# A change to a kernel

A Trainium2 kernel in Tile. Each change is traced through the code before it is run; then its result is given, and at the end why.

## The inputs

From the reference program:

~~~python
D_MODEL = 1024
BATCH = 1
SEQ = 2048
DEPTH = 1
MIX_WIDTH = D_MODEL
SB_WIDTH = D_MODEL // 2
SB_HEADS = 8
SB_HEAD_DIM = SB_WIDTH // SB_HEADS
POOL_WIDTH = MIX_WIDTH - SB_WIDTH
POOL_WINDOWS = (2, 4, 8, 16)
POOL_GROUPS = len(POOL_WINDOWS)
POOL_GROUP_DIM = POOL_WIDTH // POOL_GROUPS
IN_WIDTH = 3 * SB_WIDTH + POOL_WIDTH
D_FF = -(-8 * D_MODEL // (3 * 256)) * 256
Q_BLOCK = 128
N_MOD = 6
EPS = 1e-6
kernel_name = "hybrid_stickbreak_pool_block"
_drawn_inputs = setup_inputs
def setup_inputs(seed: int = 0) -> dict:
    key = jax.random.key(seed)
    ks = jax.random.split(key, 16)
    f32 = jnp.float32
    def nrm(k, shape, fan_in):
        return jax.random.normal(k, shape, f32) * fan_in ** -0.5
    def gain(k):
        return 1.0 + 0.05 * jax.random.normal(k, (DEPTH, D_MODEL), f32)
    return {
        "x": jax.random.normal(ks[0], (BATCH, SEQ, D_MODEL), f32),
        "c": jax.random.normal(ks[1], (BATCH, D_MODEL), f32),
        "w_cond": nrm(ks[2], (DEPTH, D_MODEL, N_MOD * D_MODEL), D_MODEL),
        "b_cond": 0.01 * jax.random.normal(ks[3], (DEPTH, N_MOD * D_MODEL), f32),
        "g_mix_pre": gain(ks[4]),
        "g_mix_post": gain(ks[5]),
        "w_in": nrm(ks[6], (DEPTH, D_MODEL, IN_WIDTH), D_MODEL),
        "w_pool": nrm(ks[7], (DEPTH, POOL_GROUPS, POOL_GROUP_DIM, POOL_GROUP_DIM), POOL_GROUP_DIM),
        "pool_scale": 1.0 + 0.1 * jax.random.normal(ks[8], (DEPTH, POOL_WIDTH), f32),
        "w_out": nrm(ks[9], (DEPTH, MIX_WIDTH, D_MODEL), MIX_WIDTH),
        "g_ffn_pre": gain(ks[10]),
        "g_ffn_post": gain(ks[11]),
        "w_gate": nrm(ks[12], (DEPTH, D_MODEL, D_FF), D_MODEL),
        "w_up": nrm(ks[13], (DEPTH, D_MODEL, D_FF), D_MODEL),
        "w_down": nrm(ks[14], (DEPTH, D_FF, D_MODEL), D_FF),
    }
def setup_inputs(seed=0):
    import zlib
    import numpy as np
    out = dict(_drawn_inputs(seed))
    spreads = {}
    factors = {'b_cond': 3.724}
    for name, (base, spread) in spreads.items():
        noise = np.random.default_rng([zlib.crc32(name.encode()), seed]).standard_normal(out[name].shape)
        drawn = base * np.exp(spread * noise) if base else spread * noise
        out[name] = __import__('jax').numpy.asarray(drawn.astype(out[name].dtype))
    for name, factor in factors.items():
        out[name] = (out[name] * factor).astype(out[name].dtype)
    return out
~~~

## The kernel

This version passes the check below. Parts that the changes do not touch are left out, as marked.

~~~python
import itertools
from contextlib import ExitStack
import concourse.bass as bass
import concourse.tile as tile
from concourse import mybir
from concourse.masks import make_identity
from concourse._compat import with_exitstack
F32 = mybir.dt.float32
F32R = mybir.dt.float32r
BF16 = mybir.dt.bfloat16
AF = mybir.ActivationFunctionType
ALU = mybir.AluOpType
ET = mybir.EngineType
PSUM = bass.MemoryType.PSUM
DRAM = bass.MemoryType.DRAM
P = 128
S = 2048
D = 1024
KC = D // P
HK = KC // 2
HEADS = 8
DH = 64
SBW = 512
NG = 4
DFF = 2816
NF = DFF // P
TB = 512
NTB = S // TB
NT = S // P
# ... lines 30 to 36 stand in the diff
LOAD_AT = (-20, -8)
SPLIT_AT = ((-14, -11, -8, -5), (-8, -6, -4, -2))
@with_exitstack
def block_kernel(ctx, tc, x, c, w_cond, b_cond, g_mix_pre, g_mix_post, w_in, w_pool,
                 pool_scale, w_out, g_ffn_pre, g_ffn_post, w_gate, w_up, w_down, out):
    nc = tc.nc
    xf = x[0]
    of = out[0]
# ... lines 45 to 47 left out
    def raw(ap):
        return ap.bitcast(F32)
    def split(hi, lo, src, low=nc.vector):
        nc.scalar.copy(hi, src)
        low.tensor_tensor(lo, src, raw(hi), ALU.subtract)
    def rows(w):
        return w.rearrange("(kc p) n -> p kc n", p=P)
    def mm3(ps, terms, first=True, last=True):
        n = len(terms)
        for i, ((lh, ll), (rh, rl)) in enumerate(terms):
            nc.tensor.matmul(ps, lh, rh, start=first and i == 0, stop=False)
            nc.tensor.matmul(ps, lh, rl, start=False, stop=False)
            nc.tensor.matmul(ps, ll, rh, start=False, stop=last and i == n - 1)
    def open_pool(stack, name, bufs=1, side=None):
        kw = {"side": side} if side else {}
        return stack.enter_context(tc.tile_pool(name=name, bufs=bufs, reuse_waits="tile", **kw))
    dram = ctx.enter_context(tc.tile_pool(name="dram", bufs=1, space=DRAM))
    const = ctx.enter_context(tc.tile_pool(name="const", bufs=1))
    def dt(name, shape):
        return dram.tile(shape, F32, tag=name, name=name)
    qd = [[dt(f"qd{i}_{tb}", [2, P, TB]) for tb in range(NTB)] for i in range(4)]
    kd = [[dt(f"kd{i}_{tb}", [2, P, TB]) for tb in range(NTB)] for i in range(4)]
    vd = [dt(f"vd{i}", [TB, HEADS, P]) for i in range(NTB)]
    mtd = [dt(f"mtd{i}", [KC, P, TB]) for i in range(NTB)]
    mld = [dt(f"mld{i}", [HK, P, TB]) for i in range(NTB)]
    x1d = [dt(f"x1d{i}", [P, D]) for i in range(NT)]
    h2d = [dt(f"h2d{i}", [P, KC, P]) for i in range(NT)]
    ga = [{n: dt(f"ga{sb}{n}", [P, NF // 2, TB]) for n in ("a11", "a12", "s1", "s2", "s3", "s4", "a22")} for sb in range(2)]
    f0d = [dt(f"f0d{i}", [P, TB]) for i in range(NT // 2)]
    lated = {n: [dt(f"late{n}{i}", [P, 4, P]) for i in range(4)] for n in ("t1", "t4")}
    td = {n: dt(f"td{n}", [P, NF // 2, TB]) for n in ("t1", "t2", "t3", "t4")}
# ... lines 79 to 81 left out
    ident = const.tile([P, P], F32, tag="ident", name="ident")
    make_identity(nc, ident)
# ... lines 84 to 87 left out
    def ft(tag, name, shape=(P, TB)):
        return fx.tile(list(shape), F32, tag=tag, bufs=FT[tag], name=name)
    def rstd_of(pool, ss, name):
        v = pool.tile([P, 1], F32, tag="rs_v", bufs=2, name=f"{name}_v")
        nc.vector.tensor_scalar(v, ss, 1.0 / D, EPS, ALU.mult, ALU.add)
# ... lines 93 to 95 left out
    def modulated_t(pool, new_ps, xs, a, b, name):
        for half in range(2):
            pt = new_ps(f"{name}_pt{half}")
            for j in range(4):
                kc = 4 * half + j
                nc.tensor.transpose(pt[:, j * P:(j + 1) * P], xs[:, kc * P:(kc + 1) * P], ident)
            h32 = ft("tr", f"{name}_h{half}", (P, 4, P)) if pool is fx else pool.tile([P, 4, P], F32, tag="h32", bufs=4, name=f"{name}_h{half}")
            for j in range(4):
                kc = 4 * half + j
                if half:
                    nc.scalar.activation(h32[:, j, :], pt[:, j * P:(j + 1) * P], AF.Identity,
                                         bias=b[:, kc:kc + 1], scale=a[:, kc:kc + 1])
                else:
                    nc.vector.tensor_scalar(h32[:, j, :], pt[:, j * P:(j + 1) * P],
                                            a[:, kc:kc + 1], b[:, kc:kc + 1], ALU.mult, ALU.add)
            yield slice(4 * half, 4 * half + 4), h32
    ph1 = ExitStack()
    order = ExitStack()
    order.enter_context(tc.manual_schedule(engines={ET.PE, ET.Activation, ET.DVE, ET.Pool}))
    psp = ctx.enter_context(tc.tile_pool(name="ps1", bufs=2, space=PSUM, reuse_waits="tile"))
    c1 = open_pool(ph1, "c1")
    wst = open_pool(ph1, "wst", bufs=2)
# ... lines 118 to 139 left out
    halo = [c1.tile([P, 16], F32, tag=f"halo{g}", name=f"halo{g}") for g in range(NG)]
    hts = ExitStack()
    wsp = open_pool(hts, "wsp", bufs=2, side="right")
    ha = open_pool(hts, "ha", side="right")
    hb = open_pool(hts, "hb", side="right")
# ... lines 145 to 177 left out
        ps = t_ps(f"cp{part}").rearrange("p (c n) -> p c n", n=64)
# ... lines 179 to 185 left out
        hi, lo = (tokp.tile([P, D], F32R, tag=tag, name=f"gs{part}{tag}") for tag in ("xt", "xs"))
# ... lines 187 to 189 left out
        for _ in range(4):
# ... lines 191 to 220 left out
        for _ in range(1 if part in (2, 5) else 4):
# ... lines 222 to 228 left out
    def rest_of_cond():
        end = iter(())
        for part in (3, 4, 2, 5):
# ... lines 232 to 237 left out
            end = cond_end(part, acc)
        for _ in end:
            yield
    def normed_rows(tb, j, xs=None, xt=None):
        t0 = tb * TB + j * P
        if xt is None:
            xt = tokp.tile([P, D], F32, tag="xt", name=f"xt{tb}_{j}")
# ... lines 245 to 249 left out
        else:
            nc.scalar.activation(xt, xs, AF.Square, accum_out=ss)
            xt = xs
# ... lines 253 to 257 left out
    def tokens(tb, k, cols=slice(0, TB)):
# ... lines 259 to 264 left out
        ht[tb] = (pool.tile([P, KC, TB], F32R, tag="hi", name=f"hth{tb}"),
                  pool.tile([P, KC, TB], F32R, tag="lo", name=f"htl{tb}"))
    def put_tokens(tb, j, xs):
        hi, lo = ht[tb]
        cols = slice(j * P, (j + 1) * P)
        for kcs, h32 in modulated_t(tokp, t_ps, xs, mods["am"], mods["bm"], f"x{tb}_{j}"):
            eng = nc.gpsimd if kcs.start == 0 else nc.vector
            def low(h=hi[:, kcs, cols], l=lo[:, kcs, cols], src=h32, eng=eng):
                nc.scalar.copy(h, src)
                eng.tensor_tensor(l, src, raw(h), ALU.subtract)
            lows.append(low)
# ... lines 276 to 288 left out
    def store_qk(tb, ps, dst, name):
        pool, tag, bufs = (tokp, "e", 2) if tb < 2 else (wst, "e", 1)
        both = pool.tile([P, 2, TB], F32R, tag=tag, bufs=bufs, name=f"{name}_{tb}")
        split(both[:, 0], both[:, 1], ps)
        nc.sync.dma_start(dst[tb].rearrange("l p t -> p l t"), raw(both))
    def pool_ops(tb, ps, g):
# ... lines 295 to 299 left out
        def take():
            if m is None:
                nc.scalar.copy(u[:, 16:], ps)
            else:
                nc.scalar.mul(u[:, 16:], ps, 1.0 / win)
                nc.scalar.copy(m, ps)
            if tb == 2:
                nc.scalar.mul(u[:, 0:16], halo[g], 1.0 / win)
            else:
                nc.gpsimd.tensor_copy(u[:, 0:16], halo[g])
            nc.gpsimd.tensor_copy(halo[g], u[:, TB:TB + 16])
        yield take
        prev, step, ahead, n = u, 1, 1, 0
        while step < win:
            cur = up.tile([P, 16 + TB], F32, tag=f"us{n % 2}", name=f"us{g}_{tb}_{step}")
            yield lambda: (nc.gpsimd if attending else nc.vector).tensor_tensor(cur[:, ahead:], prev[:, ahead:],
                                                  prev[:, ahead - step:16 + TB - step], ALU.add)
            prev, step, ahead, n = cur, 2 * step, ahead + 2 * step, n + 1
        if m is None:
            m = up.tile([P, TB], F32, tag="um", name=f"um{g}_{tb}")
        def mean():
# ... lines 321 to 324 left out
            nc.vector.scalar_tensor_tensor(m, prev[:, 16:], 1.0 / win, u[:, 16:], ALU.mult, ALU.subtract)
            if tb == 0:
                first = up.tile([P, 16], F32, tag="uf", name=f"uf{g}")
                nc.vector.tensor_tensor(first[:, 0:win], prev[:, 16:16 + win], rcnt[:, 0:win], ALU.mult)
                nc.vector.tensor_tensor(m[:, 0:win], first[:, 0:win], u[:, 16:16 + win], ALU.subtract)
# ... lines 330 to 332 left out
    attending = False
# ... lines 334 to 344 left out
    def chunk_load(chunk, th, pair=None, w32=None):
        kind, m = chunk
        nm = f"w{kind}{m}_{th}"
        if w32 is None:
            w32 = wst.tile([P, KC, P], F32, tag="w32", name=f"{nm}_32")
        n0 = base[kind] + m * P
        nc.sync.dma_start(w32, rows(w_in)[:, :, n0:n0 + P])
        return (w32, *(pair or (wsp.tile([P, KC, P], F32R, tag="wh", name=f"{nm}_h"),
                                wsp.tile([P, KC, P], F32R, tag="wl", name=f"{nm}_l"))))
    def chunk_split(c, part):
        ks = slice(2 * part, 2 * part + 2)
        split(c[1][:, ks, :], c[2][:, ks, :], c[0][:, ks, :], nc.gpsimd)
    def pieces(th, chunks, tasks, loaded):
        loaded = dict(enumerate(loaded))
        todo = {}
        for n in {n: 0 for n, _ in tasks if n not in loaded}:
            at = KC * [n for n, _ in tasks].index(n)
            todo.setdefault(at + LOAD_AT[th], []).append((n, None))
# ... lines 363 to 367 left out
        for i, (n, tb) in enumerate(tasks):
            kind, m = chunks[n]
            ps = mm_ps(f"{kind}{m}_{tb}", attending)
            for k in range(KC):
# ... lines 372 to 375 left out
                mm3(ps, [((w[1][:, k, :], w[2][:, k, :]), tokens(tb, k))],
                    first=k == 0, last=k == KC - 1)
# ... lines 378 to 388 left out
    def take_chunk(chunk, tb, ps):
        kind, m = chunk
        if kind == "u":
            ops = pool_ops(tb, ps, m)
# ... lines 393 to 396 left out
    def v_pieces(wvs, pool):
        for tb in (1, 0, 2, 3):
            for j in range(4):
                ps = mm_ps(f"v{tb}_{j}")
                cols = slice(j * P, (j + 1) * P)
                for k in range(KC):
                    mm3(ps, [(tokens(tb, k, cols), (wvs[0][:, k, :], wvs[1][:, k, :]))],
                        first=k == 0, last=k == KC - 1)
# ... lines 405 to 417 left out
        for n, _ in enumerate(main):
# ... lines 419 to 422 left out
        for ops, _, _ in sides:
# ... lines 424 to 427 left out
    early = [hb.tile([P, 4, D], F32, tag=tag, name=f"early_{tag}") for tag in ("hi", "lo")]
# ... lines 429 to 431 left out
    turned = hc.tile([P, KC, TB], F32, tag="hi", name="turned")
    wcs = hc.tile([P, 4, 2, TB], F32, tag="lo", name="wcs")
# ... lines 434 to 442 left out
    halves = [slice(half * TB, (half + 1) * TB) for half in range(2)]
# ... lines 444 to 472 left out
        ps = t_ps(f"am_columns{half}").rearrange("p (c n) -> p c n", n=64)
# ... lines 474 to 486 left out
        hi, lo = tokens(tb, kc)
        a, b = mods["am"][:, kc:kc + 1], mods["bm"][:, kc:kc + 1]
        h32 = tokp.tile([P, TB], F32, tag="h32", bufs=4, name=f"h{tb}_{kc}")
        nc.scalar.activation(hi, src, AF.Identity, bias=b, scale=a)
# ... lines 491 to 506 left out
        if (n, tb) not in first_ps:
            first_ps[n, tb] = first_banks.get((n, tb), z_ps)(f"first{n}_{tb}")
        ps = first_ps[n, tb]
# ... lines 510 to 527 left out
    raws = hb.tile([P, 4, D], F32, tag="hi", name="raws")
    sums.append(psum("z0", 1, "am1"))
    def early_chunk(n):
        loaded.append(chunk_load(chunks[n], 0, [tokp.tile([P, KC, P], F32R, tag=("xs", "xt")[n - 2], name=f"early{n}{l}") for l in "hl"],
# ... lines 532 to 565 left out
    for scale in scales:
# ... lines 567 to 573 left out
    spare = hc.tile([P, 4, D], F32, tag="hi", name="spare")
    rest = rest_of_cond()
    for scale in scales:
# ... lines 577 to 582 left out
    ht[1] = [hb.tile([P, 2, HK, TB], F32R, tag="hi", name="ht1a"), hc.tile([P, 2, HK, TB], F32R, tag="lo", name="ht1b")]
# ... lines 584 to 615 left out
    def v_weight_ops():
        condst.close()
        pool = open_pool(pro, "wv", bufs=2, side="right")
        wvs.extend((pool, pool.tile([P, KC, SBW], F32R, tag="wvh", bufs=1, name="wvh"),
                    pool.tile([P, KC, SBW], F32R, tag="wvl", bufs=1, name="wvl")))
        for j in range(4):
            cols = slice(j * P, (j + 1) * P)
# ... lines 623 to 625 left out
            for part in range(4):
                ks = slice(2 * part, 2 * part + 2)
# ... lines 628 to 632 left out
    def pool_map_ops():
# ... lines 634 to 637 left out
        for g in range(NG):
            wp.append([pool.tile([P, P], F32R, tag=f"wp{n}{g}", bufs=1, name=f"wp{n}{g}") for n in "hl"])
            pt = t_ps(f"wpt{g}")
            nc.tensor.transpose(pt[:, 0:P], p32[:, g], ident)
            nc.vector.tensor_scalar_mul(p32[:, g], pt[:, 0:P], colv[:, 64 + g:65 + g])
            yield
            split(*wp[g], p32[:, g])
            yield
    def out_weight_ops():
        w32 = hc.tile([P, KC, TB], F32, tag="hi", name="wo32")
        parts = hc.tile([P, 2, 4, TB], F32R, tag="lo", name="wo_parts")
        jobs = [(k, half) for k in (4, 5, 6, 7, 0, 1, 2, 3) for half in range(2)]
        def load(i):
            k, half = jobs[i]
            nc.sync.dma_start(w32[:, i % KC], w_out[k * P:(k + 1) * P, half * TB:(half + 1) * TB])
        def store(i):
            k, half = jobs[i]
            for l in range(2):
                nc.sync.dma_start(wod[k][l][:, half * TB:(half + 1) * TB], raw(parts[:, l, i % 4]))
        for i in range(4):
            load(i)
        for _ in range(4):
            yield
        pss = {}
        for i in range(len(jobs) + 1):
            if i < len(jobs):
                split(parts[:, 0, i % 4], parts[:, 1, i % 4], w32[:, i % KC], (nc.gpsimd, nc.vector)[i % 2])
                if jobs[i][0] < 4:
                    store(i)
            if i + 4 < len(jobs):
                load(i + 4)
            yield
            if i in pss:
                split(parts[:, 0, (i - 2) % 4], parts[:, 1, (i - 2) % 4], pss[i])
                store(i - 2)
                yield
            if i and jobs[i - 1][0] >= 4:
                pss[i + 1] = av_ps(f"wf{i}")
                mm3(pss[i + 1], [(wp[jobs[i - 1][0] - 4], (parts[:, 0, (i - 1) % 4], parts[:, 1, (i - 1) % 4]))])
                yield
    wp = []
    first_filler = chunk_load(("q", 0), 1)
    def first_filler_ops():
        for part in range(4):
            chunk_split(first_filler, part)
            yield
    weave(v_pieces(wvs[1:], wvs[0]), [(token_ops(2), 30, 3), (token_ops(3), 62, 3), (pool_map_ops(), 2, 2), (out_weight_ops(), 34, 2), (first_filler_ops(), 20, 4)])
    drain_small()
    pro.close()
    att = open_pool(ph1, "att", bufs=2)
    qkp = open_pool(ph1, "qk", bufs=2)
    kv = {}
    def block_loads(h, tb):
        hp, j = h // 2, h % 2
        r = slice(j * DH, (j + 1) * DH)
        kt = qkp.tile([P, TB], F32R, tag="kt", bufs=6, name=f"kt{h}_{tb}")
        vt = att.tile([P, 4, P], F32R, tag="vt", bufs=7, name=f"vt{h}_{tb}")
        kv[h, tb] = kt, vt
        qt = qkp.tile([P, 2, TB], F32R, tag="qt", name=f"qt{h}_{tb}")
        for l in range(2):
            half = slice(l * DH, (l + 1) * DH)
            nc.sync.dma_start(raw(qt[half]), qd[hp][tb][:, r, :].rearrange("l d t -> d l t"))
            nc.sync.dma_start(raw(kt[half]), kd[hp][tb][l, r, :])
        nc.sync.dma_start(raw(vt), vd[tb][:, h, :].rearrange("(b p) e -> p b e", p=P))
        return qt
    qts, carries, avs, wss = {}, {}, {}, {}
    scans, run = [], {}
    def weights_step(u, i, group):
        h, tb, sc = u
        kt, qt = kv[h, sc][0], qts[h, tb]
        L = (i + 1) * P if sc == tb else TB
        low = (sc - group[-1]) * TB
        nm = f"{h}_{tb}_{sc}_{i}"
        z = z_ps(f"z{nm}")
# ... lines 712 to 725 stand in the diff
        diag = group[0] == tb
        N = parts[0][2] + parts[0][3]
        carry = carries.pop(i, None)
        if carry is None:
            nc.gpsimd.memset(pr[:, N:N + 1], 0.0)
        else:
            nc.gpsimd.tensor_copy(pr[:, N:N + 1], carry)
        nc.vector.tensor_tensor_scan(pr[:, 0:N][:, ::-1], pr[:, 0:N][:, ::-1], begin[:, 2 * TB - N:][:, ::-1],
                                     zero if carry is None else carry, ALU.mult, ALU.max if diag else ALU.bypass)
# ... lines 735 to 742 stand in the diff
        i0 = b if sc == tb else 0
        lo0 = i0 * P
        nm = f"{h}_{tb}_{sc}_{b}"
        wt = t_ps(f"wt{nm}")
        for i in range(i0, 4):
            nc.tensor.transpose(wt[:, i * P:(i + 1) * P], wss[u][i][:, b * P:(b + 1) * P], ident)
        wh = att.tile([P, TB], F32R, tag="wth", bufs=4, name=f"wth{nm}")
        wl = att.tile([P, TB], F32R, tag="wtl", bufs=4, name=f"wtl{nm}")
        split(wh[:, lo0:], wl[:, lo0:], wt[:, lo0:])
        return wh, wl, lo0
    def values_step(u, b, wh, wl, lo0):
        h, tb, sc = u
        hp, j = h // 2, h % 2
        first = sc == tb and b == 0
        last = sc == 0 and b == 3
        if first:
            avs[h, tb] = av_ps(f"av{h}_{tb}")
        av = avs[h, tb]
        vb = kv[h, sc][1][:, b, :]
        nc.tensor.matmul(av[:, lo0:], vb, wh[:, lo0:], start=first, stop=False)
        nc.tensor.matmul(av[:, lo0:], vb, wl[:, lo0:], start=False, stop=last)
        if last:
            end = (h, tb) == (HEADS - 1, NTB - 1)
            o1 = (up if end else wsp).tile([P, TB], F32, tag="um" if end else "o1", bufs=1, name=f"o1_{h}_{tb}")
            nc.scalar.copy(o1, av)
            for part, dst in enumerate((mtd, mld)):
                (nc.scalar if end else nc.sync).dma_start(dst[tb][hp, j * DH:(j + 1) * DH, :], o1[part * DH:(part + 1) * DH])
    def unit_loads(u):
        h, tb, sc = u
        if sc == tb:
# ... lines 773 to 777 left out
    def fillers():
        yield from pieces(1, chunks, tasks, [first_filler])
        while small or urgent:
            run_small()
            yield
    tasks = [(n, tb) for n in range(len(chunks) - 2) for tb in (2, 3)]
    tasks += [(n, tb) for tb in (2, 3) for n in (len(chunks) - 2, len(chunks) - 1)]
    fill = fillers()
    N_PIECES = 9 * 2 * len(chunks) + 10
    units = [(h, tb, sc) for h in range(HEADS) for tb in range(NTB) for sc in range(tb, -1, -1)]
    area = [2.5 if tb == sc else 4.0 for _, tb, sc in units]
    groups = [(h, tb, g) for h in range(HEADS) for tb in range(NTB)
              for g in ([(2,), (1, 0)] if tb == 2 else [(sc, sc - 1) if sc else (sc,) for sc in range(tb, -1, -2)])]
    wo, wo_next = [], 0
    HB_FREE = N_PIECES - 10 - 18 + 1
    END = 78
    START = 34
    for _ in range(START):
        next(fill)
    taken = START
    attending = True
    begin = psum("z2", 1, "begin")
    nc.vector.memset(begin, 0.0)
    begin = begin.bitcast(BF16)
    ident16 = att.tile([P, P], BF16, tag="ident16", bufs=1, name="ident16")
    nc.vector.tensor_copy(ident16, ident)
    nc.tensor.transpose(begin[:, 2 * TB - P:], ident16, ident16)
    z_ps, t_ps, av_ps, mm_only = bank_cycle(*('z0', 'z1')), bank_cycle(*('w0', 'w1', 'a1')), bank_cycle(*('a0',)), bank_cycle(*('mm',))
    steps = [((h, tb, sc), i, g) for h, tb, g in groups for i in range(4) for sc in g]
    turns = [((h, tb, sc), b) for h, tb, g in groups for sc in g for b in range(4)]
    def wo_load():
        nonlocal wo_next
        for l in range(2):
            nc.sync.dma_start(raw(wo[wo_next][l]), wod[wo_next][l])
        wo_next += 1
    SEQUENCE = [sb * NT // 2 + half * 4 + i for sb in range(2) for i in range(4) for half in range(2)]
    mixed = {}
    f_ps = bank_cycle("z0", "z1", "z2", "mm", "w0", "w1", "a0", "a1")
    def mix_load(T):
        tb, cols = T // 4, slice((T % 4) * P, (T % 4 + 1) * P)
        m32 = (wst if T in SEQUENCE[:2] else op0).tile([P, KC, P], F32, tag="w32", name=f"m32_{T}")
        nc.sync.dma_start(m32, mtd[tb][:, :, cols].rearrange("k p t -> p k t"))
        if T in SEQUENCE[:2]:
            if not l32s:
                both = wst.tile([P, 2, TB], F32R, tag="e", bufs=1, name="l32s")
                l32s.extend(raw(both[:, n]).rearrange("p (k t) -> p k t", k=HK) for n in range(2))
# ... lines 824 to 828 left out
    def mix_add(T, m32, l32):
        nc.gpsimd.tensor_tensor(m32[:, 0:HK], m32[:, 0:HK], l32, ALU.add)
        return T, m32
    def mix_split(T, m32):
        mh = wsp.tile([P, KC, P], F32R, tag="wh", name=f"mh_{T}")
        ml = wsp.tile([P, KC, P], F32R, tag="wl", name=f"ml_{T}")
        for half in range(2):
            ks = slice(4 * half, 4 * half + 4)
            split(mh[:, ks], ml[:, ks], m32[:, ks])
        return T, mh, ml
    def mix_products(T, mh, ml):
        pss = []
        for nh in range(2):
            cs2 = slice(nh * TB, (nh + 1) * TB)
            pss.append(f_ps(f"mix{T}_{nh}"))
            for k in range(KC):
                mm3(pss[nh], [((mh[:, k, :], ml[:, k, :]), (wo[k][0][:, cs2], wo[k][1][:, cs2]))],
                    first=k == 0, last=k == KC - 1)
                yield
        mixed[T] = pss
    FIRST_LOADS = (len(steps) - 14, len(steps) - 10)
    FIRST_SPLITS = (len(steps) - 3, len(steps) + 2)
    FIRST_ADDS = (len(steps) - 6, len(steps) - 1)
    PER_STEP = 3
    firsts, products, l32s = [], [], []
    def mix_pieces(count):
        while products and count:
            if next(products[0], 0) == 0:
                products.pop(0)
            else:
                count -= 1
    waiting = []
    spent = 0.0
    for n in range(len(steps) + OFF):
        begun = None
        if len(waiting) > LAG:
            begun = waiting.pop(0)
            if begun[1] or begun[0][1] != begun[0][2]:
                values_step(*begun)
                begun = None
        due = bool(scans)
        if n < len(steps):
            u, i, group = steps[n]
            if i == 0:
                unit_loads(u)
            weights_step(u, i, group)
            spent += 2.5 if u[1] == u[2] else 4.0
        if due:
            scan_step(*scans.pop(0))
        if n >= OFF:
            u, b = turns[n - OFF]
            waiting.append((u, b, *turn_step(u, b)))
        if begun is not None:
            values_step(*begun)
        goal = START + (N_PIECES - START) * spent / (4 * sum(area[:END]))
        while fill is not None and taken < goal:
            taken += 1
            if next(fill, 0) == 0:
# ... lines 887 to 894 left out
        if n in FIRST_LOADS:
            firsts.append(mix_load(SEQUENCE[FIRST_LOADS.index(n)]))
        if n in FIRST_SPLITS:
            products.append(mix_products(*mix_split(*firsts.pop(0))))
        if n in FIRST_ADDS:
            firsts[0] = mix_add(*firsts[0])
        if n >= len(steps):
# ... lines 902 to 906 left out
    order.close()
    ph1.close()
    ring = open_pool(ctx, "ring", bufs=RB)
# ... lines 910 to 914 left out
        used[0] += 1
        pool = fx if fx is not None and used[0] % (RB + 1) == 0 else ring
        return [pool.tile([P, TB], F32R, tag=f"w{n}", bufs=1 if pool is fx else RB, name=f"{name}_{n}") for n in "hl"]
    def new_ops(pool, sb, names):
# ... lines 919 to 925 stand in the diff
    ops = new_ops(open_pool(h2st, "ops0"), 0, EARLY)
    op2st = ExitStack()
    op0 = open_pool(op2st, "op0")
    op = open_pool(op2st, "op2", bufs=2)
    gm = op.tile([P, D], F32, tag="gm", bufs=1, name="gm")
    nc.sync.dma_start(gm, gmd)
    def after_mix(T):
        pss = mixed.pop(T)
        xt = op.tile([P, D], F32, tag="xt", name=f"xr{T}")
        nc.sync.dma_start(xt, xf[T * P:(T + 1) * P, :])
        ss = op.tile([P, 2], F32, tag="ss", name=f"mss{T}")
        x1 = op.tile([P, D], F32, tag="x1", name=f"x1_{T}")
        halves = [slice(nh * TB, (nh + 1) * TB) for nh in range(2)]
        for nh in range(2):
            nc.scalar.activation(x1[:, halves[nh]], pss[nh], AF.Square, accum_out=ss[:, nh:nh + 1])
        nc.vector.tensor_tensor(ss[:, 0:1], ss[:, 0:1], ss[:, 1:2], ALU.add)
# ... lines 942 to 951 stand in the diff
        return xs
    held_rows = {}
    def put_h2(T, xs, pool=None):
        i, second = T % NTS % HK, T % NTS >= HK
        cols = slice(i * P, (i + 1) * P)
        for kcs, h32 in modulated_t(pool or op, f_ps, xs, mods["af"], mods["bf"], f"f{T}"):
            nc.sync.dma_start(h2d[T][:, kcs, :], h32)
# ... lines 959 to 961 left out
            if not second:
                n = "b11" if low_k else "b21"
                put(ops, n, cols, h32)
# ... lines 965 to 967 left out
            else:
                t3, t2 = held_rows["b12"], held_rows["b11"]
                nc.vector.tensor_tensor(t3, h32, t3, ALU.subtract)
                put(ops, "t3", cols, t3)
                nc.vector.tensor_tensor(t2, t3, t2, ALU.add)
                put(ops, "t2", cols, t2)
                for n, t in (("t1", h32), ("t4", held_rows["b21"])):
                    nc.gpsimd.tensor_tensor(t, t, t2, ALU.subtract)
                    nc.sync.dma_start(lated[n][i], t)
    steps = []
# ... lines 978 to 982 left out
    def matrix(kind, src, sb, j, take):
# ... lines 984 to 986 left out
        def load():
            pool = ring if kind == "g" else fx
            st["w32"] = w32 = pool.tile([P, 2, KC, P], F32, tag="w32", bufs=1, name=f"{name}_32")
            for i, f in enumerate((j, j + HF)):
                (nc.scalar if turn_back else nc.sync).dma_start(w32[:, i], rows(src)[:, :, f * P:(f + 1) * P])
            st["a11"], st["a12"], st["s1"], st["a22"] = quarters(w32)
        def s3():
            st["s3"] = ft("sr", f"{name}_s3")
            nc.gpsimd.tensor_tensor(st["s3"], st["a11"], st["s1"], ALU.subtract)
        def s1():
            nc.gpsimd.tensor_tensor(st["s1"], st["s1"], st["a22"], ALU.add)
        def s2():
            st["s2"] = ft("sr", f"{name}_s2")
# ... lines 1000 to 1023 left out
                st["ps"] = ps = f_ps(f"{t}_{name}")
# ... lines 1025 to 1041 left out
    def gate_up(sb, j):
# ... lines 1043 to 1049 left out
        def take_up(i, tb, ps, rest):
            s = ss[i, tb]
            u = ft("cu", f"cu{sb}_{j}_{i}{tb}")
            nc.vector.tensor_tensor(u, ps, rest, ALU.add)
            nc.gpsimd.tensor_tensor(s, s, u, ALU.mult)
# ... lines 1055 to 1058 left out
            s3, s2, s4 = (ft("gs", f"g{n}{sb}_{j}") for n in ("s3", "s2", "s4"))
            def sums():
                for n, t, x, y, op in (("s3", s3, a11, s, ALU.subtract), ("s1", s, s, a22, ALU.add),
# ... lines 1062 to 1065 left out
            if j == HF - 1:
                slow.append(sums())
# ... lines 1068 to 1072 left out
        if sb == 0 and j > 0:
            for i, at in [(j - 1, {HF - 2: 7, HF - 1: 1}.get(j, 10))] + [(j, 9)] * (j == HF - 1):
                for n, op in zip((8, 5, 4, 2, 0), down_sums(i)):
                    r[at].ahead.append((n, op))
        return r
    def combine(eng, b11, b12, b21, b22):
        for n, t, x, y, op in (("t3", b12, b22, b12, ALU.subtract), ("t2", b11, b12, b11, ALU.add),
                               ("t1", b22, b22, b11, ALU.subtract), ("t4", b21, b21, b11, ALU.subtract)):
            eng.tensor_tensor(t, x, y, op)
            yield n, t
    def down_sums(j):
        st = []
        def load():
            for i, n0 in ((j, 0), (j, TB), (j + HF, 0), (j + HF, TB)):
                st.append(ft("tr", f"wd{i}_{n0}"))
                nc.sync.dma_start(st[-1], w_down[i * P:(i + 1) * P, n0:n0 + TB])
            st.append(combine(nc.gpsimd, *st))
# ... lines 1090 to 1092 left out
        return [load] + [one] * 4
    def raw_tokens(tags, sb, i):
        r = []
        for n, tag in enumerate(tags):
            t = ft(tag, f"hs{sb}_{i}_{n}", (P, HK, P))
            half, k = n % 2, n // 2 * HK
# ... lines 1099 to 1120 stand in the diff
        yield
    def token_operands():
        raw = raw_tokens(["sr"] * 4, 1, 0)
        yield
        for i in range(HK):
            cols = slice(i * P, (i + 1) * P)
            b11, b12, b21, b22 = raw
            for n, t in (("b11", b11), ("b21", b21), ("b22", b22)):
                put(ops, n, cols, t)
                yield
            for n, t in combine(nc.gpsimd, *raw):
                yield
                put(ops, n, cols, t)
            if i + 1 < HK:
                raw = raw_tokens(["sr"] * 4, 1, i + 1)
                yield
    def down(sb, dn):
        st = {}
        slots = ["s"] * 4 + ["u2", "u2", "u3", "u3"]
        wd_rows = w_down.rearrange("(i j p) n -> i p j n", p=P, i=2)
        quads = []
        def start():
            st["gf"] = gf = ft("gf", f"gf{sb}", (P, D))
            nc.sync.dma_start(gf, gfd)
            st["ss"] = dn().tile([P, NTS, 2], F32, tag="fss", bufs=1, name=f"fss{sb}")
            for n in ("v", "u"):
                st[n] = [ft(slots.pop(0), f"y{sb}_{n}{i}") for i in range(HK)]
        def add_block(ps, i, j, g, w):
            cols = slice(i * P, (i + 1) * P)
            mm3(ps, [((g[0][:, cols], g[1][:, cols]), w)], first=j == 0, last=j == HF - 1)
        def phase(n, a, b, parts, held=0):
# ... lines 1152 to 1157 left out
            def chunk(j):
                name = f"{sb}{n}_{j}"
                def load_g():
                    m = min(QF, HF - held - j)
                    t = (ring, fx)[len(quads) % 2].tile([P, 4, TB], F32, tag="w32", bufs=1, name=f"g{name}")
                    quads.append(t)
                    ph["gq", j // QF] = t
                    nc.sync.dma_start(t[:, 0:m], ga[sb][a][:, j:j + m, :])
                def load_w():
                    ph["w", j] = t = ft("tr", f"w{name}")
# ... lines 1168 to 1177 left out
                        ph["ps"] = [f_ps(f"dn{sb}{n}_{i}") for i in range(HK)]
# ... lines 1179 to 1189 left out
            if held:
                raw = {}
                def load_held(kind, rows_of):
                    raw[kind] = t = dn().tile([P, held, TB], F32, tag=f"r{kind}", bufs=1, name=f"r{kind}{sb}{n}")
# ... lines 1194 to 1218 left out
        def add(t, ps, rest):
            nc.vector.tensor_tensor(t, ps, rest, ALU.add)
        def half_done(t, row, half, junk, eng=nc.gpsimd):
# ... lines 1222 to 1228 left out
            st["x1", row] = [row_tile(tag, "x1b", row) for tag in ("cu", "s")]
# ... lines 1230 to 1243 left out
        def finish_half(row, c, half):
            r = st["ss"][:, row, 0:1]
            T = sb * NTS + row
            x1 = st["x1", row][half]
# ... lines 1248 to 1268 left out
        def p2_done(i, ps):
            first_half_done(i, ps)
            if sb:
                r = st["ss"][:, i, 0:1]
                nc.vector.tensor_scalar(r, r, 1.0 / D, EPS, ALU.mult, ALU.add)
# ... lines 1274 to 1277 left out
        def p6(i, ps):
            add(st["u"][i], ps, st["u"][i])
        def p7(i, ps):
            add(st["v"][i], ps, st["u"][i])
# ... lines 1282 to 1288 left out
        def p4(i, ps):
            add(st["v"][i], ps, st["v"][i])
# ... lines 1291 to 1298 left out
        def p3_weigh(i, ps):
            nc.vector.tensor_tensor(st["u"][i], st["u"][i], st["gf"][:, TB:], ALU.mult)
# ... lines 1301 to 1305 left out
        for n, a, b, parts in (
# ... lines 1307 to 1310 left out
                ("p5", "s1", "t1", [p6, p5, p5_done]),
                ("p4", "a22", "t4", [p4, lambda i, ps: half_done(st["v"][i], HK + i, 0, ps), lambda i, ps: norm(HK + i), p4_end]),
                ("p3", "s4", "b22", [p6, p3_done, lambda i, ps: norm(i), p3_end])):
            r += phase(n, a, b, parts, HELD if sb and n == "p3" else 0)
        r[0].ahead.append((0, start))
        return r
    dnst = ExitStack()
    pools = {}
# ... lines 1319 to 1324 stand in the diff
        def last():
            h2st.close()
            pools[1] = open_pool(dnst, "dn1")
        r = []
        for sb in range(2):
            for j in range(HF):
                r += gate_up(sb, j)
            d = down(sb, lambda sb=sb: pools[sb])
            d[0].ahead.insert(0, (0, last if sb else switch))
# ... lines 1334 to 1337 left out
    steps, ops1_at = halves()
    ahead = {}
    for n, s in enumerate(steps):
        for k, do in s.ahead:
            ahead.setdefault(max(n - k, -1), []).append(do)
    split_to = 0
    def split_up_to(n):
        nonlocal split_to
        while split_to < len(steps) and sum(s.pairs for s in steps[n:split_to + 1]) <= PAIRS:
            steps[split_to].split()
            split_to += 1
    late = []
    def produce(T):
        nonlocal fx, split_to
        if T == SEQUENCE[-1]:
            ahead[-1].pop(0)()
            while split_to < 2:
                steps[split_to].split()
                split_to += 1
        if T not in mixed:
            for _ in mix_products(*mix_split(*mix_add(*mix_load(T)))):
                pass
# ... lines 1360 to 1378 stand in the diff
    for n, s in enumerate(steps):
        for do in ahead.get(n, []):
            do()
        s.ps = s.mm()
# ... lines 1383 to 1385 left out
        if n in sides:
            side = sides[n]()
# ... lines 1388 to 1390 left out
        elif side is not None and (n < HF or n % 4) and next(side, 0) == 0:
            side = None
        for k, do in s.take:
            takes.setdefault(n + k, []).append(do)
# ... lines 1395 to 1397 left out
    order2.close()
    dnst.close()
# ... lines 1400 to 1402 left out
def kernel(**inputs):
# ... lines 1404 to 1408 left out
    for name in _INS:
        a = _np.ascontiguousarray(inputs[name])
        arrays[f"in_{name}_dram"] = a
        args.append(nc.dram_tensor(f"in_{name}_dram", a.shape, mybir.dt.from_np(a.dtype), kind="ExternalInput").ap())
# ... lines 1413 to 1417 left out
~~~

## The check

Each version is built for the chip and then run in the instruction-level simulator with its race detector on. The run must end, and the outputs must be finite and agree with the reference within bounds. A version can fail by a data race, a semaphore race, a deadlock, NaN or inf, wrong values, a read of memory that it has not written, or a refusal by the build. The simulator fills memory that was never written with NaN and refuses most reads of bytes that still belong to an earlier tile. Tile gives a tile its slot at its first write; tiles of one tag take their slots in the order in which the code first writes them, while other ready work may be reordered; a deadlock over slots is found when the kernel is built.

## Change 1, to the kernel above

~~~diff
--- before.py
+++ after.py
@@ -30,7 +30,7 @@
 EPS = 1e-6
 LAG = 2
 OFF = 11
-PRB = 3
+PRB = 10
 FT = {"sr": 4, "p1": 1, "u2": 2, "u3": 2, "u4": 1, "cu": 2, "s": 6, "gs": 3, "tr": 4, "gf": 1}
 PAIRS, HELD = 6, 4
 RB = PAIRS - 1
@@ -712,14 +712,14 @@
         keys = kt[:, 0:L]
         nc.tensor.matmul(z[:, 0:L], qt[:, 0, i * P:(i + 1) * P], keys, start=True, stop=False)
         nc.tensor.matmul(z[:, 0:L], qt[:, 1, i * P:(i + 1) * P], keys, start=False, stop=True)
-        w = att.tile([P, TB], F32, tag="w", bufs=OFF + 9, name=f"w{nm}")
-        nc.scalar.activation(w[:, 0:L], z[:, 0:L], AF.Sigmoid, scale=0.125)
+        sg = att.tile([P, TB], F32, tag="sg", bufs=6, name=f"sg{nm}")
+        nc.scalar.activation(sg[:, 0:L], z[:, 0:L], AF.Sigmoid, scale=0.125)
         if sc == group[0]:
             run["pr"] = att.tile([P, 2 * TB + 1], F32, tag="pr", bufs=PRB, name=f"pr{nm}")
             run["parts"] = []
         pr = run["pr"]
         nc.scalar.activation(pr[:, low:low + L], z[:, 0:L], AF.Sigmoid, scale=-0.125)
-        run["parts"].append((u, w, low, L))
+        run["parts"].append((u, sg, low, L))
         if sc == group[-1]:
             scans.append((tb, i, group, pr, run["parts"], nm))
     def scan_step(tb, i, group, pr, parts, nm):
@@ -735,8 +735,9 @@
         if group[-1]:
             carries[i] = att.tile([P, 1], F32, tag=f"carry{i}", bufs=2, name=f"carry{nm}")
             nc.gpsimd.tensor_copy(carries[i], pr[:, 0:1])
-        for u, w, low, L in parts:
-            nc.gpsimd.tensor_tensor(w[:, 0:L], w[:, 0:L], pr[:, low + 1:low + L + 1], ALU.mult)
+        for u, sg, low, L in parts:
+            w = pr[:, low + 1:low + L + 1]
+            nc.gpsimd.tensor_tensor(w, sg[:, 0:L], w, ALU.mult)
             wss.setdefault(u, []).append(w)
     def turn_step(u, b):
         h, tb, sc = u
@@ -919,7 +920,8 @@
         return {n: (pool.tile([P, HK, TB], F32R, tag=f"{n}h", bufs=1, name=f"{n}h{sb}"),
                     pool.tile([P, HK, TB], F32R, tag=f"{n}l", bufs=1, name=f"{n}l{sb}")) for n in names}
     EARLY = ("b11", "b21", "t2", "t3")
-    LATE = ("t1", "t4", "b22")
+    LATE = ("b22", "t1", "t4")
+    b22st = ExitStack()
     def put(ops, n, cols, src, low=nc.vector):
         split(ops[n][0][:, :, cols], ops[n][1][:, :, cols], src, low)
     h2st = ExitStack()
@@ -942,10 +944,15 @@
         r = rstd_of(op, ss[:, 0:1], f"mr{T}")
         for nh in range(2):
             nc.vector.scalar_tensor_tensor(x1[:, halves[nh]], pss[nh], r, gm[:, halves[nh]], ALU.mult, ALU.mult)
-            nc.gpsimd.tensor_tensor(x1[:, halves[nh]], x1[:, halves[nh]], xt[:, halves[nh]], ALU.add)
-        nc.sync.dma_start(x1d[T], x1)
+            eng = nc.vector if T == SEQUENCE[-1] else nc.gpsimd
+            eng.tensor_tensor(x1[:, halves[nh]], x1[:, halves[nh]], xt[:, halves[nh]], ALU.add)
+        end = T == SEQUENCE[-1]
+        if not end:
+            nc.sync.dma_start(x1d[T], x1)
         s2 = op.tile([P, 1], F32, tag="s2", name=f"s2_{T}")
         nc.scalar.activation(xt, x1, AF.Square, accum_out=s2)
+        if end:
+            nc.scalar.dma_start(x1d[T], x1)
         r2 = rstd_of(op, s2, f"fr{T}")
         xs = ft("gf", f"x1s{T}", (P, D)) if T == SEQUENCE[-1] else xt
         nc.vector.tensor_scalar_mul(xs, x1, r2)
@@ -1099,22 +1106,24 @@
             nc.sync.dma_start(t, h2d[sb * NTS + half * HK + i][:, k:k + HK, :])
             r.append(t)
         return r
+    late_slots = ["tr"] * 4 + ["gs"] * 3 + ["u4"]
+    late_todo = [(n, i) for n in LATE for i in range(HK)]
+    late_raw = []
+    def late_load(count):
+        for n, i in late_todo[len(late_raw):len(late_raw) + count]:
+            t = ft(late_slots[len(late_raw) % len(late_slots)], f"{n}{i}_raw", (P, HK, P))
+            nc.sync.dma_start(t, lated[n][i] if n in lated else h2d[HK + i][:, HK:KC, :])
+            late_raw.append((n, i, t))
+    late_done = [0]
+    def late_put():
+        n, i, t = late_raw[late_done[0]]
+        late_done[0] += 1
+        put(ops, n, slice(i * P, (i + 1) * P), t)
+        late_load(1)
     def late_operands():
-        slots = ["tr"] * 4 + ["gs"] * 3 + ["u4"]
-        todo = [(n, i) for n in LATE for i in range(HK)]
-        raw = []
-        def load():
-            if len(raw) < len(todo):
-                n, i = todo[len(raw)]
-                t = ft(slots[len(raw) % len(slots)], f"{n}{i}_raw", (P, HK, P))
-                nc.sync.dma_start(t, lated[n][i] if n in lated else h2d[HK + i][:, HK:KC, :])
-                raw.append(t)
-        for _ in slots:
-            load()
-        for m, (n, i) in enumerate(todo):
-            put(ops, n, slice(i * P, (i + 1) * P), raw[m])
-            load()
-            if m % 2:
+        while late_done[0] < len(late_todo):
+            late_put()
+            if late_done[0] % 2 == 0:
                 yield
         yield
         put_h2(*late.pop(0), fx)
@@ -1319,6 +1328,7 @@
     def halves():
         def switch():
             nonlocal ops, h2st
+            b22st.close()
             h2st.close()
             h2st = ExitStack()
             ops = new_ops(open_pool(h2st, "ops1"), 1, EARLY + LATE)
@@ -1360,19 +1370,24 @@
         if T == SEQUENCE[-1]:
             hts.close()
             fx = open_pool(ctx, "fx", side="right")
+            pools[0] = open_pool(ctx, "dn0", side="right")
             ahead[-1].pop(3)()
+            ops.update(new_ops(open_pool(b22st, "ops0c", side="right"), 0, LATE[:1]))
     for n, T in enumerate(SEQUENCE):
         late.append((T, after_mix(T)))
+        if T == SEQUENCE[-1]:
+            late_load(2 * HK)
         if T != SEQUENCE[-1]:
             produce(SEQUENCE[n + 1])
         if len(late) > 1:
             put_h2(*late.pop(0))
+    for _ in range(HK):
+        late_put()
     op2st.close()
     order2 = ExitStack()
     order2.enter_context(tc.manual_schedule(engines={ET.PE, ET.Activation, ET.DVE, ET.Pool}))
-    pools[0] = open_pool(ctx, "dn0", side="right")
     sides = {0: late_operands, ops1_at: token_operands}
-    ops.update(new_ops(open_pool(h2st, "ops0b"), 0, LATE))
+    ops.update(new_ops(open_pool(h2st, "ops0b"), 0, LATE[1:]))
     takes, side, slow = {}, None, []
     for do in ahead.pop(-1):
         do()
~~~

### Trace

1. Hunks in diff order.
   - `PRB` goes from 3 to 10.
   - `weights_step`: tag `w` (20 slots of [P, 512]) is replaced by tag `sg` (6 slots). `parts` now holds `sg`.
   - `scan_step`: the product goes to `pr[:, low+1:low+L+1]`, and `wss` holds that view of `pr`.
   - `LATE` is reordered and the stack `b22st` added.
   - `after_mix`: the last T uses DVE for its add and the ACT queue for the `x1d` store.
   - `late_operands` is split into `late_load`, `late_put` and a driver.
   - `switch` closes `b22st`.
   - `produce` opens `dn0` and `ops0c` on the right. Eight loads and then four puts, each with one more load, are issued early. `ops0b` holds only `LATE[1:]`.

2. Space in `att`. Before: 20 x 2048 + 3 x 4100 = 53260 bytes. After: 6 x 2048 + 10 x 4100 = 53288 bytes. Growth is 28 bytes before rounding of slots, and at most a couple of hundred after it. The question is small and is left there.

3. In-place product. `nc.gpsimd.tensor_tensor(w, sg[:, 0:L], w, ALU.mult)` has output and second input on the same elements, all in SBUF, fp32, so GpSimd may take it. For a pair (3,2), the first part has low 512 and covers columns 513..1024 when L is 512; the second has low 0 and covers 1..512. These do not overlap. The carry is copied from `pr[:, 0:1]`, a column no product writes. The values are right.

4. Slots of `sg`. A tile is written at step n and read in the scan of its group, which `due` runs in the iteration after the step of the group's last unit. For a pair, about three or four are live at once. Six suffice.

5. Slots of `pr`. The life of a `pr` used to end at its scan. Now `turn_step` reads it: `nc.tensor.transpose(..., wss[u][i][:, b * P:(b + 1) * P], ident)`. It therefore lives until the last turn of its group, and turn t runs in iteration t + OFF = t + 11. Is 10 enough?
   Groups per head are (0), (1,0), (2), (1,0), (3,2), (1,0). `steps` gives 4, 8, 4, 8, 8, 8 entries. One `pr` is made per (group, i), so a single makes one every step and a pair one every two steps.
   First writes for head 0:
   - pr0-3 at n = 0, 1, 2, 3.
   - pr4-7 at 4, 6, 8, 10.
   - pr8-11 at 12, 13, 14, 15.
   - pr12-15 at 16, 18, 20, 22.
   Last reads:
   - pr0-3 belong to a diagonal single, where turn b reads only i >= b, so pr i ends at 11 + i, thus 11..14.
   - pr4-7 hold group (1,0) of tb 1, turns 4..11. The turns of sc = 0 have i0 = 0 and read all four i, the last at turn 11, in iteration 22.
   - pr8-11 end at 23..26.
   - pr12-15 end at 34.

6. Live set at n = 20. pr14 takes its first write from `nc.scalar.activation(pr[:, low:low + L], z[:, 0:L], ...)`. Released by then are pr0-3. Still to be read in iteration 22 or later are pr4-7, pr8-11, pr12 and pr13: ten tiles in ten slots. Whatever slot the allocator would choose, none is free. The activation must wait for a whole tile to be released, and the earliest releases are pr4-7, by the transposes of iteration 22.

7. Does that wait only stall, or close a cycle? PE, ACT, DVE and Pool are under `tc.manual_schedule`, so each runs in written order.
   - ACT stands at the `pr` activation of step 20, after the `sg` one. It still has to read z20.
   - PE in iteration 20 goes on: transposes of turn 9 use one of `w0, w1, a1`, whose earlier users were split before.
   - PE in iteration 21: the z matmul takes the other of `z0, z1`, last used by z19. ACT finished with z19 before step 20. The transposes of turn 10 take another bank, freed by an earlier split.
   - PE in iteration 22: `weights_step` comes before `turn_step`. Its z matmul needs the bank of z20, since `bank_cycle(*('z0', 'z1'))` has two names. That bank is not free until the `pr` activation of step 20 has read z20.
   So ACT(pr14, n = 20) waits for PE transposes of turn 11 (n = 22). Those stand behind PE z22, which waits for ACT(pr14, n = 20). The cycle is closed.

8. Can an escape exist in the bank count? The body of `bank_cycle` is left out. The eight names in `f_ps = bank_cycle("z0", "z1", "z2", "mm", "w0", "w1", "a0", "a1")` match the eight PSUM banks the Trainium skill gives, so each name is one bank and `z0, z1` hold two tiles. `begin` occupies z2. Matmuls on PE also do not pass each other, since that skill lets only LDWEIGHTS be pulled ahead. No escape is seen.

9. Was the old form free of this? With 20 `w` slots, one per step, w5's last read is in iteration 22, before w25's first write, and w4 ends sooner. The tightest case, a two-unit group starting at b, needs b..b+18, 19 tiles. The old 20 suffices. For `pr`, a long run of pairs likewise needs b, b+2, ..., b+18, exactly 10. So 10 fits pairs alone, while the single (2), which makes four tiles in four steps, breaks the count. The same recurs after tb 0 of the next head: pr20-23 end at 50 while pr30 is first written at 48.

10. Late operands. `late_load(2 * HK)` loads the b22 rows from `h2d[4..7]`, stored many T before, and four `t1` rows from `lated`, written by the second-half `put_h2` of T 4..7, also before. Each tag's slots (`tr` 4, `gs` 3, `u4` 1) hold the first eight. `late_put` then frees `tr` before `late_load(1)` reuses it. `ops["b22"]` exists from `produce(SEQUENCE[-1])`, which runs before the puts, and `t1`, `t4` come from `ops0b` before `late_operands` starts. These close.

11. `after_mix` for the last T. `x1` is summed on DVE, read by ACT for the square and stored from the ACT queue with Tile's dependency. Operands are SBUF. It closes. The right-side space for `ops0c` (16 KiB) beside `dn0` cannot be totalled, since the sizes of the neighbours are partly left out.

12. Weighing. The slot shortage at n = 20 of head 0 is certain on every schedule, because the four engines are held in program order, and it is a cycle over slots, which the build finds. The right-side space is only an open possibility. Forecast: the build stops with a deadlock over tag `pr`.

Verdict before the run: it deadlocks (chance of passing: 4 in 100).

### Result

The version deadlocked.

~~~text
DeadlockException: Deadlock detected!
Tile wo_hahi_9811 (needed by I-9813, InstDMACopy from kernel.py::812) is waiting for a slot of tag 'hi' of pool 'ha' (bufs=1); all of that tag's slots are held by hth3_2146.
Tile wo_halo_9812 (needed by I-9814, InstDMACopy from kernel.py::812) is waiting for a slot of tag 'lo' of pool 'ha' (bufs=1); all of that tag's slots are held by htl3_2147.
Tile wo_hbhi_8903 (needed by I-8905, InstDMACopy from kernel.py::812) is waiting for a slot of tag 'hi' of pool 'hb' (bufs=1); all of that tag's slots are held by hth2_1849.
Tile wo_hblo_8904 (needed by I-8906, InstDMACopy from kernel.py::812) is waiting for a slot of tag 'lo' of pool 'hb' (bufs=1); all of that tag's slots are held by htl2_1850.
Tile vt1_3_4124 (needed by I-4130, InstDMACopy from kernel.py::701) is waiting for a slot of tag 'vt' of pool 'att' (bufs=7); all of that tag's slots are held by vt0_0_2760, vt0_1_2812, vt0_2_2912, vt0_3_3194, vt1_0_3556, vt1_1_3655, vt1_2_3843.
Tile wu1_1_32_4419 (needed by I-4420, InstDMACopy from kernel.py::351) is waiting for a slot of tag 'w32' of pool 'wst' (bufs=2); all of that tag's slots are held by wk1_1_32_3093, wu0_1_32_3767.
Tile qt1_0_3557 (needed by I-3558, InstDMACopy from kernel.py::699) is waiting for a slot of tag 'qt' of pool 'qk' (bufs=2); all of that tag's slots are held by qt0_2_2913, qt0_3_3195.
Tile kt1_2_3842 (needed by I-3846, InstDMACopy from kernel.py::700) is waiting for a slot of tag 'kt' of pool 'qk' (bufs=6); all of that tag's slots are held by kt0_0_2759, kt0_1_2811, kt0_2_2911, kt0_3_3193, kt1_0_3555, kt1_1_3654.
Tile pr0_2_1_2_3109 (needed by I-3110, InstActivation from kernel.py::721) is waiting for a slot of tag 'pr' of pool 'att' (bufs=10); all of that tag's slots are held by pr0_1_1_0_2824, pr0_1_1_1_2844, pr0_1_1_2_2867, pr0_1_1_3_2887, pr0_2_1_0_3014, pr0_2_1_1_3060, pr0_2_2_0_2924, pr0_2_2_1_2943, pr0_2_2_2_2965, pr0_2_2_3_2988.
[cut]
~~~

## Trying a fix

Steps 5 to 7 found this: `pr0_2_1_2` is the trace's pr14. The ten holders are `pr0_1_1_0` to `_3` (pr4-7), `pr0_2_2_0` to `_3` (pr8-11) and `pr0_2_1_0`, `pr0_2_1_1`. Single groups need slots of their own; the cut message's other printed waits follow.

~~~diff
--- before.py
+++ after.py
@@ -31,5 +31,5 @@
 LAG = 2
 OFF = 11
-PRB = 10
+PRB = 9
 FT = {"sr": 4, "p1": 1, "u2": 2, "u3": 2, "u4": 1, "cu": 2, "s": 6, "gs": 3, "tr": 4, "gf": 1}
 PAIRS, HELD = 6, 4
@@ -713,8 +713,8 @@
         nc.tensor.matmul(z[:, 0:L], qt[:, 0, i * P:(i + 1) * P], keys, start=True, stop=False)
         nc.tensor.matmul(z[:, 0:L], qt[:, 1, i * P:(i + 1) * P], keys, start=False, stop=True)
-        sg = att.tile([P, TB], F32, tag="sg", bufs=6, name=f"sg{nm}")
+        sg = att.tile([P, TB], F32, tag="sg", bufs=3, name=f"sg{nm}")
         nc.scalar.activation(sg[:, 0:L], z[:, 0:L], AF.Sigmoid, scale=0.125)
         if sc == group[0]:
-            run["pr"] = att.tile([P, 2 * TB + 1], F32, tag="pr", bufs=PRB, name=f"pr{nm}")
+            run["pr"] = att.tile([P, len(group) * TB + 1], F32, tag=f"pr{len(group)}", bufs=PRB if len(group) == 2 else 4, name=f"pr{nm}")
             run["parts"] = []
         pr = run["pr"]
~~~

Singles written at 12..15 reuse slots released at 11..14. Pairs need nine: at n = 34 ACT waits for transposes of that same iteration, behind z34, whose bank is already free. An `sg` is read two iterations after its write, so three suffice. With 32-byte padding the three tags take 51616 bytes, below the original 53344. The same-iteration wait and the untotalled right-side space of `ops0c` remain risks; passing is likelier than not. Chance of passing: 71 in 100.

The patched version passed the check.

The run confirms that the slots suffice and that the hunks the stop had hidden pass; it was not run on a chip. The patch cures the fault for the check. It gives up depth: `sg` has 3 slots, and the second `pr` of the pair group begun at n = 32 waits. "An `sg` is read two iterations after its write" holds only for a pair's first unit; the others are read after one. No run tested `bufs=3` alone. "Single groups need slots of their own" is too strong: by the same count eleven shared `pr` slots would also leave only waits for transposes of the same iteration, for example at n = 22. No run tried that.

## Why change 1 failed

Under `manual_schedule`, on the engines it lists, at least one instruction that releases a slot of the tag must not need the waiting instruction, or one written after it on the same engine, either itself or through what stands before it in program order. Need of the waiting engine's earlier work is harmless: z34 needs only ACT's reads of z32. The rule comes from the code's slot counts and Tile's slot waits. Before the change a `pr` died at its scan, and the long life up to `turn_step` fell on `w`, with 20 slots, one taken per step.

On a chip. The build stops while the instructions are being ordered, so no program exists and nothing reaches a chip.

The trace in hindsight. The forecast was right, and steps 5 to 7 decided it.

Step 9, "needs b..b+18, 19 tiles", is false. The tile of step b belongs to the first unit, whose turns end in iteration b+14; only the second unit's tiles, from b+1, last until b+18, so the span is 18. The old 20 suffices either way. Its "exactly 10" for a run of pairs is the count without any wait. Nine are enough to avoid the cycle, because the tenth tile's wait ends with transposes of its own iteration, as in the patched version.

Step 8, and the fix's "whose bank is already free", rest on the left-out body of `bank_cycle`; both runs fit that reading. Step 11 left the right-side space open. The patched version keeps the late-operand and `ops0c` lines and passed, so that space suffices.

To carry over. When a change makes a tile live longer, as by storing a result inside a buffer that used to die early, recount that tag's slots from first write to the new last read, through the group sequence that allocates fastest just before or after one that holds longest. Then check whether, in program order, the releasing instruction stands behind one that needs the waiting instruction or a later one on its engine.
